# A change to a kernel

A Trainium2 kernel in raw Bass. Each change is traced through the code before it is run; then its result is given, and at the end why.

## The inputs

From the reference program:

~~~python
D_MODEL = 1024
BATCH = 1
SEQ = 512
DEPTH = 1
DEC_BATCH = 8
DEC_SEQ = 8
PAST_LEN = 1024
PAGE_SIZE = 128
HEAD_DIM = 64
MIX_WIDTH = D_MODEL
GROUP_WIDTH = MIX_WIDTH // 4
N_GROUP_HEADS = GROUP_WIDTH // HEAD_DIM
H_RWKV = N_GROUP_HEADS
H_FOX = N_GROUP_HEADS
H_MOBA = N_GROUP_HEADS
H_SB = N_GROUP_HEADS
H_ATT = H_FOX + H_MOBA + H_SB
RWKV_DECAY_RANK = 64
RWKV_A_RANK = 64
RWKV_GATE_RANK = 128
N_RWKV_COLS = 3 * GROUP_WIDTH + RWKV_DECAY_RANK + RWKV_A_RANK + RWKV_GATE_RANK
N_IN = N_RWKV_COLS + 3 * H_ATT * HEAD_DIM + H_FOX
D_FF = 4 * D_MODEL
MOBA_BLOCK = 256
MOBA_TOPK = 3
Q_BLOCK = 128
MOBA_Q_BLOCK = 64
RMS_EPS = 1e-6
RWKV_GN_EPS = 64e-5
RWKV_DECAY_OFFSET = 0.5
FORGET_BIAS = 3.0
POOL_NUM = 5
POOL_DEN = 4
kernel_name = 'hybrid_rwkv7_fox_moba_stickbreaking_step'
~~~

The reference program's inputs, by name, type and shape:

~~~text
x_prompt: float32 [1, 512, 1024]
x_sample: float32 [8, 8, 1024]
cache_kv: float32 [1, 80, 128, 2, 12, 64]
cache_logf: float32 [1, 80, 128, 4]
state_wkv: float32 [1, 8, 4, 64, 64]
state_shift: float32 [1, 8, 1024]
page_table: int32 [8, 8]
attn_norm: float32 [1, 1024]
w_in: float32 [1, 1024, 3332]
rwkv_mu: float32 [1, 1024]
rwkv_w0: float32 [1, 256]
rwkv_w_up: float32 [1, 64, 256]
rwkv_a0: float32 [1, 256]
rwkv_a_up: float32 [1, 64, 256]
rwkv_g_up: float32 [1, 128, 256]
rwkv_k_k: float32 [1, 256]
rwkv_k_a: float32 [1, 256]
rwkv_r_k: float32 [1, 4, 64]
rwkv_gn_w: float32 [1, 256]
rwkv_gn_b: float32 [1, 256]
q_norm: float32 [1, 8, 64]
k_norm: float32 [1, 8, 64]
b_forget: float32 [1, 4]
w_out: float32 [1, 1024, 1024]
mlp_norm: float32 [1, 1024]
w_mlp_up: float32 [1, 1024, 4096]
w_mlp_down: float32 [1, 4096, 1024]
~~~

## The kernel

This version passes the check below. Parts that the changes do not touch are left out, as marked.

~~~python
from contextlib import ExitStack
import numpy as np
import concourse.bass as bass
from concourse import mybir
F32 = mybir.dt.float32
I32 = mybir.dt.int32
F32R = mybir.dt.float32r
ALU = mybir.AluOpType
ACT = mybir.ActivationFunctionType
AX = mybir.AxisListType
D = 1024
SEQ, DB, DT = 512, 8, 8
NS = DB * DT
T = SEQ + NS
PAST, PAGE = 1024, 128
# ... lines 16 to 18 left out
AW = H_ATT * HD
N_RW = 1024
DFF = 4 * D
KT = D // 128
CH = 64
NCH = T // CH
TILES = [(i * 128, 128) for i in range(4)] + [(SEQ, NS)]
# ... lines 26 to 31 left out
KEYS = PAST + NS
# ... lines 33 to 42 left out
N_RC = 2112
S_MASK, S_HB, S_IOTA, S_QBD = 0, 256, 512, 516
N_SC = S_QBD
NG_B = 4
A_FROM = 23
N_W = 3 * 4096 + 64
# ... lines 49 to 59 left out
    rc = np.zeros((128, N_RC), np.float32)
    same = q[:, None] // DT == t[None, :] // DT
    for at, keep in ((R_SU, q[:, None] < t[None, :]), (R_IU, q[:, None] <= t[None, :])):
# ... lines 63 to 88 left out
def build(nc, d, o):
    ctx = ExitStack()
    with ctx:
        def sb(name, shape, dt=F32):
            return ctx.enter_context(nc.sbuf_tensor(name, shape, dt))
        def sem(name):
            return ctx.enter_context(nc.semaphore(name))
        cst = sb("cst", [128, N_CST])
        with ExitStack() as early:
            rcL, prm0, VQL = (early.enter_context(nc.sbuf_tensor(n, shape, dt)) for n, shape, dt in (
                ("rcL", [128, N_RC], F32R), ("prm0", [128, N_PRM], F32), ("VQL", [128, 7680], F32R)))
        rc = sb("rc", [128, N_RC])
        prm = sb("prm", [128, N_PRM])
        VQ = sb("VQ", [128, 7680])
# ... lines 103 to 108 left out
        with ExitStack() as before:
            W, HM, QK, AR = (before.enter_context(nc.sbuf_tensor(n, shape, F32)) for n, shape in (
# ... lines 111 to 115 left out
        WL = sb("WL", [128, 2, 2048], F32R)
        Wraw = sb("Wraw", [128, 2, 2048])
        WH = sb("WH", [128, 2, 2048], F32R)
        h2L = sb("h2L", [128, 8, T], F32R)
        h2H = sb("h2H", [128, 8, T], F32R)
# ... lines 121 to 128 stand in the diff
        mixT = HM
        qT, kT = QK[:, 0:6, :], QK[:, 6:12, :]
        ring = VQ[:, 5 * AW:].rearrange("p (g t c) -> p g t c", g=2, t=5)
        x2 = VQ[:, 0:5 * D].rearrange("p (t c) -> p t c", t=5)
# ... lines 133 to 141 left out
        ARf = AR[:, :, :].rearrange("p a c -> p (a c)")
# ... lines 143 to 197 left out
        NP_ = 3
# ... lines 199 to 217 left out
        Z = [[ARf[:, at2 + x * KEYS:at2 + (x + 1) * KEYS] for x in range(3)], [Zw[:, 0, :], Zw[:, 1, :], X4[:, 0:KEYS]]]
        T1 = ARf[:, at1:at1 + KEYS]
        at3 = at2 + 3 * KEYS
        KTr = [KTw[:, c, :] for c in range(3)] + [ARf[:, at3:at3 + 512]]
        PTr = [ARf[:, a:a + 3 * 128] for a in (at3 + 512, at1 + KEYS, at1 + KEYS + 3 * 128)]
        assert at1 + KEYS + 6 * 128 <= 7 * 2 * T and at3 + 512 + 3 * 128 <= 16 * 2 * T
# ... lines 224 to 231 stand in the diff
        in_resid = sem("in_resid")
# ... lines 233 to 236 left out
        in_lf = sem("in_lf")
# ... lines 238 to 244 stand in the diff
        a_step = sem("a_step")
# ... lines 246 to 324 left out
        ys_ready = sem("ys_ready")
# ... lines 326 to 348 stand in the diff
        o_early = sem("o_early")
# ... lines 350 to 360 left out
        in_raw = [sem(f"in_raw{i}") for i in range(2)]
# ... lines 362 to 364 left out
        w_up = d["w_mlp_up"][0].rearrange("(k p) c -> p k c", p=128)
        w_dn = d["w_mlp_down"][0].rearrange("(k p) c -> p k c", p=128)
        QC = 384
        QH = QC // 2
# ... lines 369 to 380 left out
        def part(whole, i, low):
            cols = P_COLS[i][1]
            at = (i % 2) * (N_W // 2 + 32) + (0 if low else 8 * cols)
# ... lines 384 to 390 left out
        def piece_wait(eng, i):
            eng.wait_ge(in_w[i % 2], 16 * (i // 2 if i % 2 == 0 else i // 2 + 1))
# ... lines 393 to 401 left out
        out_raw = [rc[:, 0:2048], W[:, 64 + 2048:64 + 4096], Wraw[:, 0, :], Wraw[:, 1, :]]
        WRAW = 64 + 4096
# ... lines 404 to 433 stand in the diff
            return ((5, 3), (2, 7), (4, 6), (1, 5), (0, 3))[p][g]
        def o_taken(p):
# ... lines 436 to 443 stand in the diff
        def orows(name, i, c0, c1):
            t0, nr = TILES[i]
            if i < 4:
                return o[name + "_prompt"][t0:t0 + nr, c0:c1]
            return o[name + "_sample"][:, c0:c1]
        def pair(n, width=2 * 288):
            return PS[:, n * 1024:(n + 1) * 1024].rearrange("p (a t) -> p a t", a=2)[:, :, 0:width // 2]
        def page_at(eng, n):
            return bass.ds(eng.value_load(pt_sb[0:1, n:n + 1], min_val=0, max_val=d["cache_kv"].shape[1] - 1), 1)
        def halves(ap):
            return ap.rearrange("p (a t) -> p a t", a=2)
# ... lines 455 to 461 left out
        BY_ACT = {"Vt": (14, 1.0), "KQt": (15, 1.0), "BEt": (17, 1.0), "KEt": (18, 1.0), "T1": (9, 1.0),
# ... lines 463 to 471 left out
        UNITS = [(qt, j) for qt in range(3) for j in range(H_ATT // 2)] + [(3, j) for j in (0, 4, 1, 5, 2, 3)]
# ... lines 473 to 512 left out
        def page_wait(eng, kind, s):
            at = page_slot(kind, s)
            same = [x for x in PAGES[:PAGES.index((kind, s)) + 1] if page_slot(*x) == at]
            eng.wait_ge(in_page[at], 64 * len(same))
        def load_pages(eng, kind, s):
            at = page_slot(kind, s)
# ... lines 519 to 531 left out
            for bb in range(NG_B):
                src = d["cache_kv"][0, homes[bb], :, int(kind == "V"), :, :]
                eng.dma_start(ring4[at][:, bb, :], src.rearrange("n t h c -> (n t) (h c)")).then_inc(in_page[at], 64 // NG_B)
        def load_forgets(eng, first, landed):
            for n in range(first, DB * NPG, 2):
                b, p = divmod(n, NPG)
                eng.dma_start(Call[4 * b:4 * b + 4, p * PAGE:(p + 1) * PAGE],
                              d["logf_t"][page_at(eng, n), :, :].rearrange("n h t -> (n h) t")).then_inc(landed, 16)
# ... lines 540 to 545 left out
        def _(sp):
# ... lines 547 to 551 left out
            def load_piece(i):
                if i >= 2:
                    sp.wait_ge(*piece_used(i - 2))
# ... lines 555 to 567 stand in the diff
            load_piece(1)
            sp.dma_start(rc[:, 0:RC_KEPT], d["rc"][:, 0:RC_KEPT]).then_inc(in_rc, 16)
# ... lines 570 to 574 left out
            sp.dma_start(knorm, d["k_norm"].rearrange("l h d -> l (h d)").to_broadcast([128, 512])).then_inc(in_kn, 16)
# ... lines 576 to 578 left out
            sp.dma_start(rc[:, RC_KEPT:], d["rc"][:, RC_KEPT:]).then_inc(in_rc, 16)
# ... lines 580 to 605 left out
            for t in OUT_TILES:
                sp.dma_start(x2[0:TILES[t][1], t, :], xrows(t)).then_inc(in_resid, 16)
            for q in range(2):
                load_mlp(q)
# ... lines 610 to 619 stand in the diff
            sp.wait_ge(shift_out, 16 * 2)
        @block.gpsimd
        def _(pool):
# ... lines 623 to 625 left out
            for g in (2, 3):
                pool.wait_ge(qk_normed, 5 * (g + 1))
                for i, (t0, nr) in enumerate(TILES):
                    c0 = (g - 2) * QC
                    pool.dma_start(orows("kv", i, c0, c0 + QC), ring[0:nr, g % 2, i, :]).then_inc((k_out, k_out1)[g - 2], 16)
# ... lines 631 to 634 left out
            for i, (t0, nr) in enumerate(TILES):
                pool.dma_start(orows("kv", i, AW, 2 * AW).rearrange("n (h c) -> n h c", h=2),
                               ring[0:nr, :, i, :]).then_inc(stored, 16)
            pool.wait_ge(logf_ready, 1)
            for i, (t0, nr) in enumerate(TILES):
                pool.dma_start(orows("logf", i, 0, 4), logf[0:nr, 4 * i:4 * i + 4]).then_inc(stored, 16)
            pool.wait_ge(rw_done, 1)
            pool.dma_start(o["wkv_prompt"], X4[:, 3648:3776]).then_inc(stored, 16)
            pool.dma_start(o["wkv_sample"], X4[:, 0:1024]).then_inc(stored, 16)
# ... lines 644 to 649 stand in the diff
            pe.wait_ge(in_cst, 16)
            def turn_row(i):
                t0, nr = TILES[i]
# ... lines 653 to 662 left out
            def mm3(out, lhs, rhs, start, stop, skip=False):
                (lH, lL), (rH, rL) = lhs, rhs
                mm(out, lH, rH, start=start, stop=False, skip_group_check=skip)
                mm(out, lH, rL, start=False, stop=False, skip_group_check=skip)
                return mm(out, lL, rH, start=False, stop=stop, skip_group_check=skip)
            def normed(k, t):
                return HR[:, k, t], hL[k // 6][:, k % 6, t]
            def tile(g, t):
# ... lines 671 to 676 left out
                bank = (n % 4) * 512
# ... lines 678 to 1048 left out
            def output(p, i):
# ... lines 1050 to 1058 left out
                wH, wL = four(out_hi[i]), four(out_lo[i])
                for k in range(4):
                    kt = 4 * (i % 2) + k
# ... lines 1062 to 1108 left out
            def turn_normed(p):
# ... lines 1110 to 1121 stand in the diff
            for p in range(1, 5):
# ... lines 1123 to 1128 left out
            def up_part(f, a):
                q = f // 2
# ... lines 1131 to 1137 stand in the diff
                    mm(out, wH[:, k, c], h2L[:, k, t], start=False, stop=False)
                pe.wait_ge(w_lo, q + 1)
                for k in range(KT):
                    last = mm(out, wL[:, k, c], h2H[:, k, t], start=False, stop=(k == KT - 1))
# ... lines 1142 to 1206 stand in the diff
            def link(ins):
                steps[0] += 1
                ins.then_inc(a_step, 1)
                act.wait_ge(a_step, steps[0])
# ... lines 1211 to 1213 left out
            def row_deviation(i):
                t0, nr = TILES[i]
                act.wait_ge(in_x[i], 16)
                f(xs[0:nr, i, :], xin[0:nr, i, :], ACT.Square, accum_out=ssq[0:nr, i:i + 1]).then_inc(squares, 1)
                act.wait_ge(squares, i + 1)
                f(rstd[0:nr, i:i + 1], ssq[0:nr, i:i + 1], ACT.Sqrt, scale=1.0 / D, bias=eps[0:nr]).then_inc(std_ready, 1)
# ... lines 1220 to 1249 left out
            def take(g, t):
# ... lines 1251 to 1257 left out
                bank = (n % 4) * 512
# ... lines 1259 to 1421 left out
            def place_result(g):
# ... lines 1423 to 1425 left out
                for k in range(2):
                    for hf in range(2):
                        rows = slice(64 * hf, 64 * hf + 64)
                        dst = mixT[rows, 2 + k:8:2, c0:c0 + NG_B * DT].rearrange("p x (b q) -> p x b q", b=NG_B)
# ... lines 1430 to 1443 left out
            for what, i in ORDER:
# ... lines 1445 to 1478 left out
                    take_result(i)
# ... lines 1480 to 1500 stand in the diff
            def split_h2(p):
                t0, nr = TILES[OUT_TILES[p]]
                act.wait_ge(h2_f, p + 1)
                f(h2H[:, :, t0:t0 + nr], h2f[:, p % 2, :, 0:nr], ACT.Copy).then_inc(h2_hi, 1)
            split_hi(0)
# ... lines 1506 to 1511 left out
            split_h2(2)
# ... lines 1513 to 1536 stand in the diff
            def link(ins):
                steps[0] += 1
                ins.then_inc(v_step, 1)
                dve.wait_ge(v_step, steps[0])
# ... lines 1541 to 1543 left out
            MUL, ADD, SUB, MAX, MIN = ALU.mult, ALU.add, ALU.subtract, ALU.max, ALU.min
# ... lines 1545 to 2087 left out
            def out_low(i):
                dve.wait_ge(o_hi, i)
                dve.wait_ge(o_ps, OUTS.index((0, 1)) + 1)
                tt(out_lo[i], out_raw[i], out_hi[i].bitcast(F32), SUB).then_inc(o_lo, 1)
# ... lines 2092 to 2095 left out
            dve.wait_ge(in_resid, 16 * 5)
            def add_product(x, bank, nr):
                if nr == 128:
                    return tt(x, x, PS[:, bank * 512:(bank + 1) * 512], ADD)
                tt(x[:, 0:256], x[:, 0:256], PS[0:NS, bank * 512:bank * 512 + 256], ADD)
                return tt(x[:, 256:512], x[:, 256:512], PS[64:64 + NS, bank * 512:bank * 512 + 256], ADD)
            def take_output(n):
                p, g = OUTS[n]
# ... lines 2104 to 2115 stand in the diff
                i = OUT_TILES[p]
                t0, nr = TILES[i]
                dve.wait_ge(x2_std, p + 1)
                link(recip(rstd[:, i:i + 1], rstd[:, i:i + 1]))
# ... lines 2120 to 2126 stand in the diff
                for k in (0, 4):
                    ins = tt(h[:, k:k + 4, :], PS[:, h2_at(p, k):h2_at(p, k) + 512].rearrange("p (k t) -> p k t", k=4)[:, :, 0:nr],
                             prm[:, C_MN + k:C_MN + k + 4].unsqueeze(2).to_broadcast([128, 4, nr]), MUL)
                ins.then_inc(h2_f, 1)
            def h2_low(p):
# ... lines 2132 to 2138 stand in the diff
            split_lo(0)
            scale_rows(0)
            take_output(5)
            split_lo(1)
# ... lines 2143 to 2152 left out
            h2_low(3)
# ... lines 2154 to 2175 stand in the diff
# ... lines 2176 to 2178 left out
    cst, rc, sc, pcst = constants()
# ... lines 2180 to 2193 left out
    arrays.update(cst=cst, rc=rc, sc=sc, pcst=pcst, prm=prm)
# ... lines 2195 to 2212 left out
~~~

## The check

Each version is built for the chip and then run in the instruction-level simulator with its race detector on. The run must end, and the outputs must be finite and agree with the reference within bounds. A version can fail by a data race, a semaphore race, a deadlock, NaN or inf, wrong values, a read of memory that it has not written, or a refusal by the build. The simulator fills memory that was never written with NaN and refuses most reads of bytes that still belong to an earlier tile. The race detector takes semaphore waits and drains, with what follows from them, as order. Queue order serves between TensorE's matmuls and transposes, except in the row-tile case below; on another engine it does not order a compute instruction's write after an earlier compute instruction's read, whatever the distance. It also counts as data races, when nothing orders them, two engines on one PSUM bank and 32-partition quadrant, reads included; two matmuls from different row tiles of one tiling mode into one bank and quadrant; and two Pool instructions in which different Q7 cores both read or both write the same 16 partitions, the cores being counted from each operand's start partition. A wait on an engine's compute instruction covers its earlier compute instructions. Most reads of SBUF or PSUM bytes last written under another tensor's name are refused, padding included.

## Change 1, to the kernel above

~~~diff
--- before.py
+++ after.py
@@ -121,8 +121,12 @@
         with ExitStack() as early:
             usR = early.enter_context(nc.sbuf_tensor("usR", [128, 36 * NS], F32R))
         us = sb("us", [128, 36, NS])
-        uH = sb("uH", [128, 16, T], F32R)
-        uL = sb("uL", [128, 16, T], F32R)
+        with ExitStack() as early:
+            Vf = early.enter_context(nc.sbuf_tensor("Vf", [128, 32, 288], F32))
+        VF = sb("VF", [128, 32, 288], F32R)
+        with ExitStack() as early:
+            Tf = early.enter_context(nc.sbuf_tensor("Tf", [128, 8, 1152], F32))
+        TF = sb("TF", [128, 8, 1152], F32R)
         PS = ctx.enter_context(nc.psum_tensor("PS", [128, 8 * 512], F32))
         ident = cst[:, K_ID:K_ID + 128]
         ones_head = cst[:, K_ONE:K_ONE + 128]
@@ -224,8 +228,24 @@
         Ys = X4[:, 2048 - AW:2048]
         X6 = VQ[:, 5 * D:]
         h2f = X6[:, 0:2048].rearrange("p (r k t) -> p r k t", r=2, k=8)
-        relu = X6[:, 0:2 * T].rearrange("p (r t) -> p r t", r=2)
-        uf = X6[:, 2 * T:4 * T].rearrange("p (r t) -> p r t", r=2)
+        yT = VQ[:, 0:8 * T].rearrange("p (d t) -> p d t", d=8)
+        relu = VQ[:, 8 * T:10 * T].rearrange("p (r t) -> p r t", r=2)
+        crossed = VQ[:, 8 * T + 288:8 * T + 864].rearrange("p (r t) -> p r t", r=2)
+        x2b = ARf[:, 9216:9216 + 5 * D].rearrange("p (t c) -> p t c", t=5)
+        P1c, U2, U3 = (rc[:, n * 288:(n + 1) * 288] for n in range(3))
+        S21 = rc[:, 864:864 + 1024]
+        B11, B21, B22 = range(3)
+        def u_block(p, which, low):
+            n = 6 * p + 2 * which + low
+            if n < 8:
+                return usR[:, n * 288:(n + 1) * 288]
+            if n < 14:
+                return VQL[:, 10 * T + (n - 8) * 288:10 * T + (n - 7) * 288]
+            if n < 22:
+                return (h2H, h2L)[(n - 14) // 4][:, (n - 14) % 4, 288:T]
+            return (WH, WL)[n - 22][:, 1, 1536:1536 + 288]
+        def u_sums(whole, p, low):
+            return whole[:, 8 * p + 4 * low:8 * p + 4 * low + 4, :]
         in_const = sem("in_const")
         in_cst = sem("in_cst")
         in_prm = sem("in_prm")
@@ -238,7 +258,6 @@
         in_lfp = sem("in_lfp")
         in_lora = sem("in_lora")
         in_kn = sem("in_kn")
-        dn_used = sem("dn_used")
         y_stored = sem("y_stored")
         stored = sem("stored")
         v_step = sem("v_step")
@@ -326,23 +345,27 @@
         yt_ps = sem("yt_ps")
         yt_ev = sem("yt_ev")
         o_ps = sem("o_ps")
-        o_ev = sem("o_ev")
+        resid_ev = sem("resid_ev")
         x2_ssq = sem("x2_ssq")
         x2_std = sem("x2_std")
         x2s_ready = sem("x2s_ready")
-        h2_ps = sem("h2_ps")
-        h2_ready = sem("h2_ready")
+        turned = sem("turned")
+        v_split = sem("v_split")
         u_ps = sem("u_ps")
-        u_ev = sem("u_ev")
-        u_relu = sem("u_relu")
+        u_act = sem("u_act")
         u_hi = sem("u_hi")
-        u_lo = sem("u_lo")
+        u_dve = sem("u_dve")
         h2_f = sem("h2_f")
         h2_hi = sem("h2_hi")
         w_hi = sem("w_hi")
         w_lo = sem("w_lo")
-        y_ps = sem("y_ps")
-        y_ready = sem("y_ready")
+        s_sum = sem("s_sum")
+        s_hi = sem("s_hi")
+        s_lo = sem("s_lo")
+        g_ps = sem("g_ps")
+        x2_home = nc.dram_tensor("x2_home", [T, D], F32, kind="Internal").ap()
+        x_copied = sem("x_copied")
+        c_sum = sem("c_sum")
         in_wp = [sem(f"in_wp{i}") for i in range(3)]
         in_wo = [sem(f"in_wo{i}") for i in range(4)]
         in_up = [sem(f"in_up{i}") for i in range(2)]
@@ -404,30 +427,62 @@
         out_lo = [None, WL[:, 0, :]] + [WR[:, WRAW + i * 2048:WRAW + (i + 1) * 2048] for i in range(2)]
         out_hi = [None, WH[:, 1, :], usR[:, 0:2048], WH[:, 0, :]]
         OUT_TILES = (4, 2, 3, 0, 1)
-        mlp = []
-        for half in range(2):
-            mlp += [w_up[:, :, half * 2048 + g * 256:][:, :, 0:256] for g in range(8)]
-            mlp += [w_dn[:, half * 16 + g * 4:half * 16 + g * 4 + 4, n * 512:(n + 1) * 512]
-                    for n in range(2) for g in range(4)]
-        NM = len(mlp)
+        NR = 4
+        N_T = 4
+        NQ = 8 * NR - 4
+        NM = NQ + 4
+        def quad_kind(i):
+            r, x = divmod(i + 4, 8)
+            return ("up" if x < 4 else "down"), r, x % 4
+        def mlp_half(q, h):
+            kind, r, j = quad_kind(q - 4) if q >= 4 else ("up", 0, q)
+            if kind == "up":
+                return w_up[:, 4 * h:4 * h + 4, (4 * r + j) * 256:(4 * r + j + 1) * 256]
+            return w_dn[:, 8 * r + h:8 * r + 8:2, j * 256:(j + 1) * 256]
         FIRST_UP = [(14336, 16384), (4608, 6656)]
         def mlp_place(ring, q):
-            k = 8 if q % 16 < 8 else 4
             if q >= 2:
-                return ring[:, q % 2, :].rearrange("p (k c) -> p k c", k=k)
+                return ring[:, q % 2, :].rearrange("p (k c) -> p k c", k=8)
             at = FIRST_UP[q][int(ring is WH)]
             if ring is Wraw:
                 ap = ARf[:, at:at + 2048]
             else:
-                whole = (uH if at < 9216 else uL)[:, :, :].rearrange("p a t -> p (a t)")
+                whole = (VF if at < 9216 else TF)[:, :, :].rearrange("p a t -> p (a t)")
                 ap = whole[:, at % 9216:at % 9216 + 2048]
-            return ap.rearrange("p (k c) -> p k c", k=k)
-        def mlp_used(q):
-            half, g = divmod(q, 16)
-            if g < 8:
-                return u_ps, 16 * half + 2 * (g + 1)
-            n, g = divmod(g - 8, 4)
-            return (dn_used, 6 * half + 3 * n + g + 1) if g < 3 else (y_ps, 5 * (2 * half + n + 1))
+            return ap.rearrange("p (k c) -> p k c", k=8)
+        def pair_used(i, p):
+            return g_ps, 7 * i + (2, 4, 6, 7)[p]
+        def pair_free(i, p):
+            return pair_used(i - 1, p) if i else (u_ps, 6 + p // 2 * 2)
+        def relu_at(f):
+            return f + f // 2 + 1
+        def squared(n):
+            return 3 * n + 3 if n < 4 else 9 + n
+        def copied(i):
+            return sum(2 - (quad_kind(x)[0] == "down" and quad_kind(x)[1] > 0) for x in range(i))
+        def form(ring, n):
+            return ring[:, n // 4, (n % 4) * 512:(n % 4 + 1) * 512].rearrange("p (k c) -> p k c", k=4)
+        def form_pair(ring, p):
+            return ring[:, p // 2, (p % 2) * 1024:(p % 2 + 1) * 1024].rearrange("p (f k c) -> p f k c", f=2, k=4)
+        def raw_block(q, i, j):
+            return mlp_place(Wraw, q)[:, 4 * j:4 * j + 4, i * 128:(i + 1) * 128]
+        def raw_pair(i, p):
+            if p == 1:
+                return S21.rearrange("p (f k c) -> p f k c", f=2, k=4)
+            return mlp_place(Wraw, i + 4)[:, 2 * p:2 * p + 4, :].rearrange("p k (f c) -> p f k c", f=2)
+        def raw_landed(eng, q):
+            eng.wait_ge(in_raw[q % 2], 32 * (q // 2))
+        def quad_bank(i, n):
+            return 4 * (i % 2) + n
+        def bank288(i, n):
+            return PS[:, quad_bank(i, n) * 512:quad_bank(i, n) * 512 + 288]
+        def pair_no(i):
+            kind, r, j = quad_kind(i)
+            return 4 * r + j
+        def h2_block(whole, j, a):
+            return whole[:, 4 * j:4 * j + 4, a * 288:(a + 1) * 288]
+        def t_block(whole, n):
+            return whole[:, n, :].rearrange("p (k t) -> p k t", k=4)
         OUTS = [(1, 0), (2, 0), (0, 1), (0, 0), (3, 0), (1, 1), (2, 1), (3, 1), (4, 1), (4, 0)]
         MIX = (4, 5, 6, 7, 0, 1, 2, 3)
         def o_bank(p, g):
@@ -436,8 +491,6 @@
             return max(OUTS.index((p, g)) for g in range(2)) + 1
         def h2_at(p, k):
             return ((5, 3), (2, 7), (4, 6), (1, 5), (2, 4))[p][k // 4] * 512 + (k % 4) * 128
-        def y_bank(half, n, t):
-            return (5 * n + t) % 8
         def xrows(i):
             t0, nr = TILES[i]
             return d["x_prompt"][0, t0:t0 + nr, :] if i < 4 else d["x_sample"].rearrange("b t c -> (b t) c")
@@ -555,13 +608,14 @@
                 c0, cols = P_COLS[i]
                 sp.dma_start(piece_raw(i), w_in[:, :, c0:c0 + cols]).then_inc(in_w[i % 2], 16)
             def load_mlp(q):
-                if q >= 4:
+                if q >= 6:
+                    sp.wait_ge(s_lo, N_T + 4 * (q - 5))
+                elif q >= 4:
                     sp.wait_ge(w_hi, q - 1)
                     sp.wait_ge(w_lo, q - 1)
-                    if (q - 2) % 16 >= 8:
-                        sp.wait_ge(*mlp_used(q - 2))
                 landed = in_up[q] if q < 2 else in_raw[q % 2]
-                sp.dma_start(mlp_place(Wraw, q), mlp[q]).then_inc(landed, 16)
+                for h in range(2):
+                    sp.dma_start(mlp_place(Wraw, q)[:, 4 * h:4 * h + 4, :], mlp_half(q, h)).then_inc(landed, 16)
             for n in range(3):
                 cols = slice(n * 128, (n + 1) * 128)
                 sp.dma_start(piece_raw(0)[:, :, cols], w_in[:, :, cols]).then_inc(in_wp[n], 16)
@@ -610,10 +664,20 @@
             sp.wait_ge(o_ps, 10)
             for q in range(2, NM):
                 load_mlp(q)
-            for i, (t0, nr) in enumerate(TILES):
-                sp.wait_ge(y_ready, 16 + i)
-                sp.dma_start(orows("y", i, 0, D), x2[0:nr, i, :]).then_inc(y_stored, 16)
-            sp.wait_ge(y_stored, 16 * 5)
+                if q == 3:
+                    sp.wait_ge(resid_ev, 10)
+                    for i, (t0, nr) in enumerate(TILES):
+                        sp.dma_start(x2_home[t0:t0 + nr, :], x2[0:nr, i, :]).then_inc(y_stored, 16)
+                elif q == NM - 2:
+                    sp.wait_ge(y_stored, 16 * 5)
+                    sp.wait_ge(g_ps, 7 * (NQ - 4))
+                    for i, (t0, nr) in enumerate(TILES):
+                        sp.dma_start(x2b[0:nr, i, :], x2_home[t0:t0 + nr, :]).then_inc(in_resid, 16)
+            for n, i in enumerate((4, 0, 1, 2, 3)):
+                t0, nr = TILES[i]
+                sp.wait_ge(resid_ev, 15 + n)
+                sp.dma_start(orows("y", i, 0, D), x2b[0:nr, i, :]).then_inc(y_stored, 16)
+            sp.wait_ge(y_stored, 16 * 10)
             sp.wait_ge(stored, 16 * (5 + 5 + 2))
             sp.wait_ge(k_out, 16 * 5)
             sp.wait_ge(k_out1, 16 * 5)
@@ -644,6 +708,23 @@
             pool.wait_ge(zn_ps, 2)
             pool.wait_ge(zn_ev, 2)
             pool.dma_start(four(out_raw[0]), w_out_piece(0)).then_inc(in_wo[0], 16)
+            tt = nc.gpsimd.tensor_tensor
+            ADD, SUB = ALU.add, ALU.subtract
+            s1, s2 = S21[:, 512:1024].rearrange("p (k c) -> p k c", k=4), S21[:, 0:512].rearrange("p (k c) -> p k c", k=4)
+            for i in range(NQ):
+                q = i + 4
+                if i:
+                    pool.wait_ge(s_lo, N_T + 4 * i)
+                else:
+                    pool.wait_ge(s_sum, N_T)
+                raw_landed(pool, q)
+                tt(s1, raw_block(q, 1, 0), raw_block(q, 1, 1), ADD).then_inc(s_sum, 1)
+                pool.wait_ge(s_sum, N_T + 4 * i + 1)
+                tt(raw_block(q, 1, 0), raw_block(q, 0, 0), raw_block(q, 1, 0), SUB).then_inc(s_sum, 1)
+                tt(s2, s1, raw_block(q, 0, 0), SUB).then_inc(s_sum, 1)
+                pool.wait_ge(s_sum, N_T + 4 * i + 3)
+                pool.wait_ge(s_lo, N_T + 4 * i + 3)
+                tt(raw_block(q, 0, 1), raw_block(q, 0, 1), s2, SUB).then_inc(s_sum, 1)
         @block.tensor
         def _(pe):
             mm, turn = nc.tensor.matmul, nc.tensor.transpose
@@ -1110,12 +1191,12 @@
                 i = OUT_TILES[p]
                 t0, nr = TILES[i]
                 pe.wait_ge(x2s_ready, p + 1)
-                pe.wait_ge(o_ev, o_taken(p))
+                pe.wait_ge(resid_ev, o_taken(p))
                 if p == 4:
                     pe.wait_ge(h2_f, 3)
                 for k in range(KT):
                     last = turn(PS[:, h2_at(p, k):h2_at(p, k) + nr], xs[0:nr, i, k * 128:(k + 1) * 128], ident[0:nr, 0:nr])
-                last.then_inc(h2_ps, 1)
+                last.then_inc(turned, 1)
             sample_output(1, range(KT))
             sample_output(0, range(2, KT))
             output(3, 1)
@@ -1131,7 +1212,7 @@
                 wH, wL = mlp_place(WH, q), mlp_place(WL, q)
                 c = slice((f % 2) * 128, (f % 2 + 1) * 128)
                 t = slice(a * 288, (a + 1) * 288)
-                out = pair(f)[:, a, :]
+                out = pair(f % 4)[:, a, :]
                 pe.wait_ge(w_hi, q + 1)
                 for k in range(KT):
                     mm(out, wH[:, k, c], h2H[:, k, t], start=(k == 0), stop=False)
@@ -1142,65 +1223,106 @@
                 return last
             for f in range(4):
                 if f == 0:
-                    pe.wait_ge(h2_ready, 3)
+                    pe.wait_ge(v_split, 3)
                     pe.wait_ge(h2_f, 4)
                 elif f == 1:
-                    pe.wait_ge(o_ev, 10)
+                    pe.wait_ge(resid_ev, 10)
                 up_part(f, 1)
                 if f == 1:
                     turn_normed(4)
-            pe.wait_ge(h2_ready, 5)
+            pe.wait_ge(v_split, 5)
             for f in range(4):
                 up_part(f, 0).then_inc(u_ps, 1)
-            for half in range(2):
-                for f in range(0 if half else 4, 16):
-                    q = 16 * half + f // 2
-                    if f % 2 == 0:
-                        pe.wait_ge(w_hi, q + 1)
-                        pe.wait_ge(w_lo, q + 1)
-                    if f >= 4:
-                        pe.wait_ge(u_relu, 16 * half + f - 3)
-                    elif half:
-                        pe.wait_ge(y_ready, 4 + 2 * f)
-                    out = pair((f + half) % 4)
-                    wH, wL = mlp_place(WH, q), mlp_place(WL, q)
-                    c = slice((f % 2) * 128, (f % 2 + 1) * 128)
-                    for k in range(KT):
-                        for a in range(2):
-                            t = slice(a * 288, (a + 1) * 288)
-                            last = mm3(out[:, a, :], (wH[:, k, c], wL[:, k, c]), (h2H[:, k, t], h2L[:, k, t]),
-                                       k == 0, k == KT - 1)
-                    last.then_inc(u_ps, 1)
-                for n in range(2):
-                    for g in range(4):
-                        q = 16 * half + 8 + 4 * n + g
-                        pe.wait_ge(w_hi, q + 1)
-                        pe.wait_ge(w_lo, q + 1)
-                        if n == 0:
-                            if g == 0:
-                                pe.wait_ge(u_relu, 16 * half + 16)
-                            pe.wait_ge(u_hi, 16 * half + 4 * g + 4)
-                            pe.wait_ge(u_lo, 16 * half + 4 * g + 4)
-                        wH, wL = mlp_place(WH, q), mlp_place(WL, q)
-                        for t, (t0, nr) in enumerate(TILES):
-                            if n == 1 and g == 0 and t >= 3:
-                                pe.wait_ge(y_ready, 10 * half + t - 2)
-                            bank = y_bank(half, n, t)
-                            for k in range(4):
-                                kt = 4 * g + k
-                                if t < 4:
-                                    last = mm3(PS[0:nr, bank * 512:(bank + 1) * 512],
-                                               (uH[:, kt, t0:t0 + nr], uL[:, kt, t0:t0 + nr]), (wH[:, k, :], wL[:, k, :]),
-                                               kt == 0, kt == 15)
-                                    continue
-                                for h, rows in enumerate((slice(0, NS), slice(64, 64 + NS))):
-                                    last = mm(PS[rows, bank * 512:bank * 512 + 256], us[:, kt, :],
-                                              mlp_place(Wraw, q)[:, k, h * 256:(h + 1) * 256], start=(kt == 0),
-                                              stop=(kt == 15), skip_group_check=True)
-                            if g == 3:
-                                last.then_inc(y_ps, 1)
-                            elif t == 4:
-                                last.then_inc(dn_used, 1)
+            for a in (1, 0):
+                for f in range(4, 8):
+                    if a:
+                        pe.wait_ge(u_act, relu_at(f - 4))
+                    last = up_part(f, a)
+                    if a == 0:
+                        last.then_inc(u_ps, 1)
+            def quad(i):
+                kind, r, j = quad_kind(i)
+                def product(n, moving, bank, start, ks=range(4)):
+                    wH, wL = form(WH, n), form(WL, n)
+                    out = bank288(i, bank)
+                    for k in ks:
+                        last = mm3(out, (wH[:, k, :], wL[:, k, :]), moving(k), start and k == 0, k == 3, skip=not start or len(ks) < 4)
+                    if 3 in ks:
+                        last.then_inc(g_ps, 1)
+                def plain(jj, a):
+                    if kind == "up":
+                        return lambda k: (h2_block(h2H, jj, a)[:, k, :], h2_block(h2L, jj, a)[:, k, :])
+                    which = {(0, 0): B11, (1, 0): B21, (1, 1): B22}[jj, a]
+                    return lambda k: (u_block(k, which, 0), u_block(k, which, 1))
+                def mixed(n):
+                    if kind == "up":
+                        return lambda k: (t_block(TF, n - 1)[:, k, :], t_block(TF, n + 3)[:, k, :])
+                    return lambda k: (VF[:, 8 * k + n - 1, :], VF[:, 8 * k + 4 + n - 1, :])
+                def forms(p):
+                    pe.wait_ge(s_hi, N_T + 4 * i + p + 1)
+                    pe.wait_ge(s_lo, N_T + 4 * i + p + 1)
+                forms(0)
+                if i < 2:
+                    pe.wait_ge(u_act, relu_at(5 + 2 * i))
+                else:
+                    pe.wait_ge(c_sum, 4 * (i - 1))
+                    pe.wait_ge(x_copied, copied(i - 1))
+                if i == 4:
+                    pe.wait_ge(s_lo, N_T)
+                first = ((0, plain(0, 0), 0), (1, mixed(3), 3), (2, mixed(2), 1), (3, mixed(1), 2))
+                if kind == "down" and j == 0:
+                    pe.wait_ge(u_dve, 3 * (4 * r + 3))
+                    pe.wait_ge(v_split, 5 + 4 * r + 3)
+                    for n, moving, bank in first:
+                        if n == 2:
+                            forms(1)
+                        product(n, moving, bank, True, range(3))
+                    pe.wait_ge(u_dve, 3 * (4 * r + 3) + 2)
+                    for n, moving, bank in first:
+                        if n == 1:
+                            pe.wait_ge(v_split, 5 + 4 * r + 4)
+                        product(n, moving, bank, False, (3,))
+                    pe.wait_ge(u_dve, 3 * (4 * r + 4))
+                else:
+                    for n, moving, bank in first:
+                        if n == 2:
+                            forms(1)
+                        product(n, moving, bank, True)
+                forms(2)
+                pe.wait_ge(x_copied, copied(i) + 1)
+                if i == NQ - 1:
+                    turn_out(0, range(6))
+                    turn_out(1, range(6))
+                product(4, plain(1, 0), 0, False)
+                pe.wait_ge(c_sum, 4 * i + 2)
+                product(5, mixed(4), 3, False)
+                if i == NQ - 1:
+                    turn_out(2, range(6))
+                    turn_out(3, range(6))
+                forms(3)
+                pe.wait_ge(c_sum, 4 * i + 3)
+                product(6, plain(1, 1), 2, False)
+            def y_at(t, k):
+                if t == 4 or k < 6:
+                    return (t % 2 * 2 if t < 4 else 0) * 512 + k * 128
+                return (2 + t // 2) * 512 + t % 2 * 256 + (k - 6) * 128
+            def turn_out(t, ks):
+                t0, nr = TILES[t]
+                if t in (2, 3) and 0 in ks:
+                    pe.wait_ge(resid_ev, 10 + t - 1)
+                elif t == 4:
+                    pe.wait_ge(resid_ev, 13)
+                elif 6 in ks:
+                    pe.wait_ge(resid_ev, 14)
+                for k in ks:
+                    last = turn(PS[0:nr, y_at(t, k):y_at(t, k) + 128], yT[:, k, t0:t0 + nr], ident)
+                last.then_inc(turned, 1)
+            for i in range(NQ):
+                quad(i)
+            pe.wait_ge(c_sum, 4 * NQ)
+            turn_out(4, range(8))
+            for t in range(4):
+                turn_out(t, range(6, 8))
         @block.scalar
         def _(act):
             steps = [0]
@@ -1480,21 +1602,17 @@
                 elif what == "T":
                     place_result(i)
             def split_hi(q):
-                if q >= NM:
-                    return
-                if q >= 4:
-                    act.wait_ge(*mlp_used(q - 2))
                 if q < 2:
-                    act.wait_ge(in_up[q], 16)
+                    act.wait_ge(in_up[q], 32)
                 else:
-                    act.wait_ge(in_raw[q % 2], 16 * (q // 2))
+                    raw_landed(act, q)
                 f(mlp_place(WH, q), mlp_place(Wraw, q), ACT.Copy).then_inc(w_hi, 1)
             split_out(2)
             split_out(3)
             def square_rows(p):
                 i = OUT_TILES[p]
                 t0, nr = TILES[i]
-                act.wait_ge(o_ev, o_taken(p))
+                act.wait_ge(resid_ev, o_taken(p))
                 f(xs[0:nr, i, :], x2[0:nr, i, :], ACT.Square, accum_out=ssq[0:nr, i:i + 1]).then_inc(x2_ssq, 1)
                 act.wait_ge(x2_ssq, p + 1)
                 f(rstd[:, i:i + 1], ssq[:, i:i + 1], ACT.Sqrt, scale=1.0 / D, bias=eps).then_inc(x2_std, 1)
@@ -1513,24 +1631,102 @@
             split_h2(3)
             square_rows(4)
             split_h2(4)
-            for half in range(2):
-                for n in range(16):
-                    m = 16 * half + n
-                    act.wait_ge(u_ps, m + 1)
-                    r, u = relu[:, m % 2, :], uf[:, m % 2, :]
-                    if half and n == 0:
-                        act.wait_ge(y_ps, 10)
-                    f(halves(r), pair((n + half) % 4), ACT.Relu).then_inc(u_relu, 1)
-                    act.wait_ge(u_relu, m + 1)
-                    if m >= 2:
-                        act.wait_ge(u_lo, m - 1)
-                    f(u, r, ACT.Square).then_inc(u_ev, 1)
-                    f(us[:, n, :], r[:, SEQ:T], ACT.Square)
-                    f(uH[:, n, :], r, ACT.Square).then_inc(u_hi, 1)
-                    if n % 2:
-                        split_hi(16 * half + n // 2 + 2)
-                for g in range(8):
-                    split_hi(16 * half + g + 10)
+            def form_hi(i, p):
+                act.wait_ge(*pair_free(i, p))
+                if p == 2:
+                    raw_landed(act, i + 4)
+                else:
+                    act.wait_ge(s_sum, N_T + 4 * i + (2, 3, 0, 4)[p])
+                if p == 3:
+                    ins = f(form(WH, 6), raw_block(i + 4, 0, 1), ACT.Copy)
+                else:
+                    ins = f(form_pair(WH, p), raw_pair(i, p), ACT.Copy)
+                ins.then_inc(s_hi, 1)
+            def high(n, which):
+                src = (relu[:, 0, 0:288], relu[:, 1, 0:288], relu[:, 1, 288:T])[which]
+                f(u_block(n % 4, which, 0), src, ACT.Copy).then_inc(u_hi, 1)
+            def high_sums(n):
+                act.wait_ge(u_dve, 3 * n + 1)
+                f(u_sums(VF, n % 4, 0), u_sums(Vf, n % 4, 1), ACT.Copy).then_inc(u_hi, 1)
+            def copy_p1(i):
+                act.wait_ge(g_ps, 7 * i + 1)
+                if i:
+                    act.wait_ge(c_sum, 4 * (i - 1) + 1)
+                f(P1c, bank288(i, 0), ACT.Copy).then_inc(x_copied, 1)
+            def last_quarter(i):
+                c22 = relu[:, 1, 288:T]
+                act.wait_ge(c_sum, 4 * i + 3)
+                link(f(c22, c22, ACT.Relu))
+                link(f(c22, c22, ACT.Square))
+                high(pair_no(i), B22)
+            def first_quarter(i):
+                kind, r, j = quad_kind(i)
+                act.wait_ge(g_ps, 7 * i + 5)
+                if kind == "down":
+                    f(yT[:, 2 * j, 0:288], bank288(i, 0), ACT.Copy).then_inc(x_copied, 1)
+                    return
+                c11 = relu[:, 0, 0:288]
+                act.wait_ge(u_dve, 3 * pair_no(i))
+                f(c11, bank288(i, 0), ACT.Relu).then_inc(x_copied, 1)
+                act.wait_ge(x_copied, copied(i + 1))
+                link(f(c11, c11, ACT.Square))
+                high(pair_no(i), B11)
+            def crossed_quarters(i):
+                act.wait_ge(c_sum, 4 * i + 4)
+                link(f(crossed, crossed, ACT.Relu))
+                f(crossed, crossed, ACT.Square).then_inc(u_act, 1)
+                act.wait_ge(u_act, squared(pair_no(i)))
+                high(pair_no(i), B21)
+            act.wait_ge(y_stored, 16 * 5)
+            for n in range(8):
+                p = n // 2
+                act.wait_ge(u_ps, n + 1)
+                if p and n % 2 == 0:
+                    act.wait_ge(u_dve, 3 * p)
+                r = relu[:, n % 2, :]
+                f(halves(r), pair(n % 4), ACT.Relu).then_inc(u_act, 1)
+                act.wait_ge(u_act, relu_at(n))
+                if n % 2 == 0:
+                    link(f(r, r, ACT.Square))
+                    if p == 2:
+                        act.wait_ge(s_sum, 1)
+                    high(p, B11)
+                else:
+                    f(r, r, ACT.Square).then_inc(u_act, 1)
+                    act.wait_ge(u_act, squared(p))
+                    high(p, B22)
+                    high(p, B21)
+                    if n < 4:
+                        split_hi(p + 2)
+                    if n == 5:
+                        form_hi(0, 0)
+                        form_hi(0, 1)
+                    high_sums(p)
+                if n == 3:
+                    for x in range(4):
+                        act.wait_ge(s_sum, x + 1)
+                        f(t_block(TF, x), t_block(Tf, (6, 5, 6, 7)[x]), ACT.Copy).then_inc(s_hi, 1)
+            form_hi(0, 2)
+            for i in range(NQ):
+                kind, r, j = quad_kind(i)
+                was_up = i > 0 and quad_kind(i - 1)[0] == "up"
+                if was_up:
+                    crossed_quarters(i - 1)
+                copy_p1(i)
+                if was_up and kind == "down":
+                    high_sums(pair_no(i - 1))
+                form_hi(i, 3)
+                if was_up and kind == "up":
+                    high_sums(pair_no(i - 1))
+                if i < NQ - 1:
+                    form_hi(i + 1, 0)
+                    form_hi(i + 1, 1)
+                if kind == "up":
+                    last_quarter(i)
+                if kind == "up" or r == 0:
+                    first_quarter(i)
+                if i < NQ - 1:
+                    form_hi(i + 1, 2)
         @block.vector
         def _(dve):
             steps = [0]
@@ -2104,12 +2300,8 @@
                 t = OUT_TILES[p]
                 t0, nr = TILES[t]
                 dve.wait_ge(o_ps, n + 1)
-                add_product(x2[0:nr, t, g * 512:(g + 1) * 512], o_bank(p, g), nr).then_inc(o_ev, 1)
+                add_product(x2[0:nr, t, g * 512:(g + 1) * 512], o_bank(p, g), nr).then_inc(resid_ev, 1)
             def split_lo(q):
-                if q >= NM:
-                    return
-                if q >= 4:
-                    dve.wait_ge(*mlp_used(q - 2))
                 dve.wait_ge(w_hi, q + 1)
                 tt(mlp_place(WL, q), mlp_place(Wraw, q), mlp_place(WH, q).bitcast(F32), SUB).then_inc(w_lo, 1)
             def scale_rows(p):
@@ -2120,7 +2312,7 @@
                 ts(xs[0:nr, i, :], x2[0:nr, i, :], rstd[0:nr, i:i + 1], None, MUL).then_inc(x2s_ready, 1)
             def take_h2(p):
                 t0, nr = TILES[OUT_TILES[p]]
-                dve.wait_ge(h2_ps, p + 1)
+                dve.wait_ge(turned, p + 1)
                 h = h2f[:, p % 2, :, 0:nr]
                 if p >= 2:
                     dve.wait_ge(h2_hi, p - 1)
@@ -2132,7 +2324,7 @@
                 t0, nr = TILES[OUT_TILES[p]]
                 h = h2f[:, p % 2, :, 0:nr]
                 dve.wait_ge(h2_hi, p + 1)
-                tt(h2L[:, :, t0:t0 + nr], h, h2H[:, :, t0:t0 + nr].bitcast(F32), SUB).then_inc(h2_ready, 1)
+                tt(h2L[:, :, t0:t0 + nr], h, h2H[:, :, t0:t0 + nr].bitcast(F32), SUB).then_inc(v_split, 1)
             for n in range(4):
                 take_output(n)
             take_output(4)
@@ -2154,22 +2346,153 @@
             scale_rows(4)
             take_h2(4)
             h2_low(4)
-            for half in range(2):
-                for n in range(16):
-                    m = 16 * half + n
-                    dve.wait_ge(u_hi, m + 1)
-                    tt(uL[:, n, :], uf[:, m % 2, :], uH[:, n, :].bitcast(F32), SUB).then_inc(u_lo, 1)
-                    if n % 2:
-                        split_lo(16 * half + n // 2 + 2)
-                for n in range(2):
-                    for g in range(3):
-                        split_lo(16 * half + 10 + 4 * n + g)
-                    for t, (t0, nr) in enumerate(TILES):
-                        dve.wait_ge(y_ps, 10 * half + 5 * n + t + 1)
-                        x = x2[0:nr, t, n * 512:(n + 1) * 512]
-                        bank = y_bank(half, n, t)
-                        add_product(x, bank, nr).then_inc(y_ready, 1)
-                    split_lo(16 * half + 13 + 4 * n)
+            def h2_raw(n, j, a):
+                return tt(t_block(Tf, n), h2_block(h2H, j, a).bitcast(F32), h2_block(h2L, j, a).bitcast(F32), ADD)
+            def t_diff(n, x, y):
+                return tt(t_block(Tf, n), t_block(Tf, x), t_block(Tf, y), SUB)
+            def t_low(n, x):
+                dve.wait_ge(s_hi, n)
+                tt(t_block(TF, n + 3), t_block(Tf, x), t_block(TF, n - 1).bitcast(F32), SUB).then_inc(s_lo, 1)
+            def turn_forms(n):
+                if n == 1:
+                    link(h2_raw(3, 0, 1))
+                    link(h2_raw(7, 0, 0))
+                    t_diff(6, 3, 7).then_inc(s_sum, 1)
+                    dve.wait_ge(s_sum, 1)
+                    t_low(1, 6)
+                elif n == 2:
+                    link(h2_raw(7, 1, 1))
+                    t_diff(5, 7, 6).then_inc(s_sum, 1)
+                    dve.wait_ge(s_sum, 2)
+                elif n == 3:
+                    t_diff(6, 7, 3).then_inc(s_sum, 1)
+                    dve.wait_ge(s_sum, 3)
+                    link(h2_raw(3, 1, 0))
+                    t_low(3, 6)
+                else:
+                    t_diff(7, 3, 5).then_inc(s_sum, 1)
+                    dve.wait_ge(s_sum, 4)
+                    t_low(2, 5)
+                    t_low(4, 7)
+            def form_lo(i, p):
+                dve.wait_ge(s_hi, N_T + 4 * i + p + 1)
+                if p == 3:
+                    ins = tt(form(WL, 6), raw_block(i + 4, 0, 1), form(WH, 6).bitcast(F32), SUB)
+                else:
+                    ins = tt(form_pair(WL, p), raw_pair(i, p), form_pair(WH, p).bitcast(F32), SUB)
+                ins.then_inc(s_lo, 1)
+            def sum_u(n):
+                r0a, r0b, r1a, r1b = (relu[:, r, c:c + 288] for r in range(2) for c in (0, 288))
+                t1, t2, t3, t4 = (Vf[:, 8 * (n % 4) + 4 + x, :] for x in range(4))
+                dve.wait_ge(u_act, squared(n))
+                link(tt(t1, r0b, r0a, SUB))
+                link(tt(t2, r1b, t1, SUB))
+                link(tt(t3, r1b, r0b, SUB))
+                tt(t4, r1a, t2, SUB).then_inc(u_dve, 1)
+            def low(n, which):
+                src = (relu[:, 0, 0:288], relu[:, 1, 0:288], relu[:, 1, 288:T])[which]
+                return tt(u_block(n % 4, which, 1), src, u_block(n % 4, which, 0).bitcast(F32), SUB)
+            def low_ends(n):
+                dve.wait_ge(u_hi, 4 * n + 2)
+                link(low(n, B11))
+                low(n, B22).then_inc(u_dve, 1)
+            def low_crossed(n):
+                dve.wait_ge(u_hi, 4 * n + 3)
+                low(n, B21).then_inc(u_dve, 1)
+            def low_sums(n):
+                dve.wait_ge(u_hi, 4 * n + 4)
+                p = n % 4
+                tt(u_sums(VF, p, 1), u_sums(Vf, p, 1), u_sums(VF, p, 0).bitcast(F32), SUB).then_inc(v_split, 1)
+            def partial_sums(i):
+                kind, r, j = quad_kind(i)
+                dve.wait_ge(x_copied, copied(i) + 1)
+                dve.wait_ge(g_ps, 7 * i + 3)
+                if i:
+                    dve.wait_ge(c_sum, 4 * i)
+                tt(U2, bank288(i, 1), P1c, ADD).then_inc(c_sum, 1)
+                dve.wait_ge(c_sum, 4 * i + 1)
+                tt(U3, bank288(i, 3), U2, ADD).then_inc(c_sum, 1)
+                dve.wait_ge(c_sum, 4 * i + 2)
+                dst = relu[:, 1, 288:T] if kind == "up" else yT[:, 2 * j + 1, 288:T]
+                if kind == "up":
+                    dve.wait_ge(u_hi, 4 * pair_no(i))
+                elif r:
+                    link(tt(dst, dst, U3, ADD))
+                dve.wait_ge(g_ps, 7 * i + 4)
+                tt(dst, bank288(i, 2), U3 if kind == "up" or not r else dst, ADD).then_inc(c_sum, 1)
+                if kind == "down" and r:
+                    both = yT[:, 2 * j:2 * j + 2, :].rearrange("p d t -> p (d t)")[:, 288:864].rearrange("p (r t) -> p r t", r=2)
+                    link(tt(both, both, U2.unsqueeze(1).to_broadcast([128, 2, 288]), ADD))
+            def first_sum(i):
+                kind, r, j = quad_kind(i)
+                y = yT[:, 2 * j, 0:288]
+                dve.wait_ge(g_ps, 7 * i + 5)
+                link(tt(y, y, bank288(i, 0), ADD))
+            def crossed_sums(i):
+                kind, r, j = quad_kind(i)
+                dve.wait_ge(g_ps, 7 * i + 7)
+                b = quad_bank(i, 2)
+                src = PS[:, b * 512:(b + 2) * 512].rearrange("p (r t) -> p r t", r=2)[:, :, 0:288]
+                dst, more = crossed, U2.unsqueeze(1).to_broadcast([128, 2, 288])
+                if kind == "down":
+                    dst = yT[:, 2 * j:2 * j + 2, :].rearrange("p d t -> p (d t)")[:, 288:864].rearrange("p (r t) -> p r t", r=2)
+                    if r:
+                        more = dst
+                tt(dst, src, more, ADD).then_inc(c_sum, 1)
+            def take_out(n, t, ks):
+                t0, nr = TILES[t]
+                if n == 0:
+                    dve.wait_ge(in_resid, 16 * 10)
+                dve.wait_ge(turned, 5 + n + 1)
+                x = x2b[0:nr, t, ks[0] * 128:(ks[-1] + 1) * 128]
+                at = (t % 2 * 2 if t < 4 else 0) * 512 if ks[0] == 0 else (2 + t // 2) * 512 + t % 2 * 256
+                tt(x, x, PS[0:nr, at:at + len(ks) * 128], ADD).then_inc(resid_ev, 1)
+            for p in range(4):
+                sum_u(p)
+                low_ends(p)
+                low_crossed(p)
+                if p < 2:
+                    split_lo(p + 2)
+                if p == 2:
+                    form_lo(0, 0)
+                    form_lo(0, 1)
+                low_sums(p)
+                if p == 1:
+                    for n in range(1, 5):
+                        turn_forms(n)
+            form_lo(0, 2)
+            for i in range(NQ):
+                kind, r, j = quad_kind(i)
+                if i:
+                    crossed_sums(i - 1)
+                was_up = i > 0 and quad_kind(i - 1)[0] == "up"
+                if i > 1 and quad_kind(i - 2)[0] == "up" and was_up:
+                    low_sums(pair_no(i - 2))
+                if was_up and kind == "down":
+                    sum_u(pair_no(i - 1))
+                    low_ends(pair_no(i - 1))
+                    low_sums(pair_no(i - 1))
+                    low_crossed(pair_no(i - 1))
+                form_lo(i, 3)
+                if was_up and kind == "up":
+                    sum_u(pair_no(i - 1))
+                    low_ends(pair_no(i - 1))
+                    low_crossed(pair_no(i - 1))
+                partial_sums(i)
+                if i == NQ - 1:
+                    take_out(0, 0, range(6))
+                    take_out(1, 1, range(6))
+                if kind == "down" and r:
+                    first_sum(i)
+                if i < NQ - 1:
+                    for p in range(3):
+                        form_lo(i + 1, p)
+            take_out(2, 2, range(6))
+            take_out(3, 3, range(6))
+            crossed_sums(NQ - 1)
+            take_out(4, 4, range(8))
+            for t in range(4):
+                take_out(5 + t, t, range(6, 8))
 def _channels(a, n):
     return np.ascontiguousarray(np.asarray(a).reshape(n, 128).T)
 def kernel(**inputs):
~~~

### Trace

1. The hunks in order.
 - Allocation: `uH`, `uL` become the overlaid pairs `Vf`/`VF` and `Tf`/`TF`, each 9216 columns.
 - Views: `yT`, `relu`, `crossed` in VQ; `x2b` in ARf; `P1c`, `U2`, `U3`, `S21` in rc; `u_block` over usR, VQL, h2H/h2L and spare WH/WL.
 - Semaphores: `o_ev` becomes `resid_ev`, `h2_ps` becomes `turned`, `h2_ready` becomes `v_split`; new are `s_sum`, `s_hi`, `s_lo`, `g_ps`, `c_sum`, `x_copied`, `u_act`, `u_dve`. DRAM `x2_home` is added.
 - Helpers: 28 "quads" (`NQ = 8 * NR - 4`), 32 weight pieces, `quad_bank(i, n) = 4 * (i % 2) + n`.
 - SP: halved weight loads, x2 saved and restored, outputs from `x2b`. Pool: four weight sums per quad.
 - PE: seven products per quad (a Strassen-Winograd scheme), then `turn_out`. ACT and DVE: forms, partial sums, final adds.

2. Overlays. VF is 32*288 = 9216 and TF is 8*1152 = 9216, as uH was (16*576). First pieces: q=0 has WL at TF 5120 and WH at TF 7168; q=1 has VF 4608 and 6656. `sum_u(0)` writes Vf 1152:2304 and `sum_u(1)` 3456:4608, clear of q=1. `sum_u(2)` starts at 4608, but waits `squared(2)`, after u_ps 6, so f=2,3 are done. `high_sums` and `low_sums` read Vf where DVE wrote Vf, and PE reads VF where VF was written. Closed.

3. `turn_forms`. Tf3=B12, Tf7=B11, Tf6=T1 (s_sum 1); Tf7=B22, Tf5=B22-T1 (2); Tf6=B22-B12 (3) after `t_low(1, 6)` had waited s_hi 1; Tf3=B21; Tf7=B21-T2 (4). ACT writes TF3 only after s_sum 4, when DVE has read Tf3. The in-place lows follow s_hi 3, 2 and 4. Does ACT at n=3 deadlock with DVE? It issues `high_sums(1)` before waiting s_sum 1, and that is what DVE's `low_sums(1)` needs. Closed.

4. Counters at the start. u_act: relu 1, relu 2, square 3, relu 4, relu 5, square 6, agreeing with `relu_at(f)` and `squared(n)`. u_hi gains 4 per pair, u_dve 3. Does `relu[:, n % 2]` at n=2 overwrite values still read? `act.wait_ge(u_dve, 3 * p)` covers `low_crossed(0)`, which itself waited u_hi 3. `u_block` n=14..21 overwrites `h2[0:4, 288:T]`: up_part a=1 of f=4..7 all precede u_ps 5, and the T-forms have read it (s_sum 4). Later plain products use only blocks (0,0) and (1,1). Closed.

5. Weights. Loads give 32 per piece, `32 * (q // 2)` is right, and q >= 6 waits `N_T + 4 * (q - 5)`, all lows of quad q-6. Pool: op 2 waits op 1, op 4 waits op 3 and s_lo +3, so forms 4 and 5 have left `raw_block(q,0,1)`. All operands start at partition 0 in SBUF, so each core stays on its own 16 partitions. Pool's next iteration waits every low of the last. Closed.

6. Algebra. Forms are A11, S3, S2, S1, A12, A22, S4. Bank 0 takes P1 then P2; bank 3 P7 then the product with T4; bank 1 P6; bank 2 P5 then P3. U2 = bank 1 + P1, U3 = bank 3 + U2, C22 = bank 2 + U3, crossed = banks 2,3 + U2. The second products wait x_copied, `c_sum 4i+2` and `4i+3`, so each intermediate value is read first. Accumulating later without start is sound by the Trainium skill's page on PSUM: the columns' bits remain set, and engine reads do not change them. Closed.

7. Bank reuse, middle trip i=10 (banks 0..3, last used by quad 8). `pe.wait_ge(c_sum, 4 * (i - 1))` = 36, the fourth increment of quad 8, `crossed_sums(8)`. Its `first_sum` is earlier on DVE. Closed for the ordinary trip: quad i is cleared only against quad i-2.

8. Round boundary i=8. PE takes k=0..2 after u_dve 21 and v_split 12, then k=3 after u_dve 23 (`low_ends(7)`); product 0 lets ACT's `copy_p1(8)` pass, then `high_sums(7)`, then DVE `low_sums(7)` to v_split 13, then `low_crossed` to 24. DVE issues them in that order, so no cycle.

9. Save and restore. SP stores x2 at q=3 after resid_ev 10. ACT waits `y_stored` 80 before writing relu. `x2b` loads after y_stored 80 and g_ps 7*24, when no up quad is left to read TF. in_resid 160 = 80 + 80. Closed.

10. The last trip, i=27 (down, r=3, j=3, banks 4..7). Before product 4, PE runs `turn_out(0, range(6))` and `turn_out(1, range(6))`. Those read `yT[:, k, t0:t0 + nr]` for k=0..5, and write PS at `(t % 2 * 2) * 512 + k * 128`: banks 0,1 for t=0, banks 2,3 for t=1. Banks 0..3 are quad 26's. Who uses them last? `crossed_sums(26)` reads banks 2 and 3 and writes the crossed part of `yT[4:6]`, which includes `yT[5, 0:288]`. It supplies c_sum 4*26+4 = 108. Does PE wait for 108 first?

11. PE's waits up to there. Quad 26 ends with `c_sum 4*26+3` = 107. Quad 27: `c_sum 4 * 26` = 104; forms(0..2), meaning s_lo and s_hi up to N_T+108+3; `x_copied copied(27)+1`. In `turn_out` with t=0 or 1 and ks=range(6), none of the three branches fires, so no wait is added. No direct wait reaches 108.

12. Transitive routes. DVE: `form_lo(27, p)` for p=0..2 is issued at the end of iteration 26, while `crossed_sums(26)` opens iteration 27, so s_lo covers only earlier work. ACT: `form_hi(27, 2)` waits g_ps 7*26+6; `copy_p1(27)` waits g_ps 7*27+1 and c_sum 105. Quad 26 is "down", so ACT's `crossed_quarters`, which would wait c_sum 108, does not run. Pool for i=27 waits s_lo N_T+108 (`form_lo(26, 3)`), then N_T+111, both earlier. SP's piece 31 waits s_lo N_T+104. No route orders `crossed_sums(26)` before the two `turn_out` calls.

13. Consequence. PE's transpose for t=0 at k=5 reads `yT[5, 0:128]`, unordered with DVE's write of it. For t=1, PE writes banks 2,3, unordered with DVE's read. The four products of quad 27 in between give DVE time, so values may well be right, but elapsed time is not order. The Trainium skill's PSUM page also makes a concurrent PE write and DVE read of one bank and quadrant a collision.

14. The tail. `turn_out(2)` and `(3)` wait resid_ev 11 and 12; `c_sum 4*NQ` precedes `turn_out(4)` with resid_ev 13; the 6..8 columns wait 14. DVE's `turned` counts 6.. agree with `take_out`. Only the early pair lacks its wait.

15. Weighing. Everything through quad 26 closes, and no cycle appeared. The missing order between `crossed_sums(26)` and `turn_out(0)`/`turn_out(1)` exists on every schedule, in SBUF (yT) and PSUM (banks 2,3). The forecast is a data race reported near the end of the MLP.

Verdict before the run: it fails with a data race (chance of passing: 10 in 100).

### Result

The version failed with a data race.

~~~text
RaceCondition: Single-core race (core 0)
READ(VQ) without proper synchronization with prior op WRITE(VQ) which is DVE instruction #1118, but this READ is only synchronized with DVE instructions through #1117.
Prior Instruction I-15296 : DVE TensorTensor wait:S[g_ps]>=189 out=[dt.float32@VQ_set+2592:[[7680, 128], [1, 576]]] in=[dt.float32@PS_set+1024:[[4096, 128], [512, 2], [1, 288]], dt.float32@VQ_set+2592:[[7680, 128], [1, 576]]] op=AluOpType.add  update:S[c_sum]++1
Current Instruction I-11275 :  PE Matmult out=[dt.float32@PS_set+640:[[4096, 128], [1, 128]]] in=[dt.float32@cst_set:[[580, 128], [1, 128]], dt.float32@VQ_set+2880:[[7680, 128], [1, 128]]] start_tensor_calc=True stop_tensor_calc=True is_transpose=True tile_size=(128, 128) tile_position=(0, 0)  update:S[turned]++1
~~~

## Trying a fix

Steps 10 to 13 found it: g_ps>=189 is crossed_sums(26), VQ+2592 is yT[4, 288:], and PE's read at VQ+2880 is yT[5, 0:128]. PE needs c_sum 108. Also, take_out(5) and take_out(7) read banks 2 and 3 while the next tile's transposes write there.

~~~diff
--- before.py
+++ after.py
@@ -1292,4 +1292,5 @@
                 pe.wait_ge(x_copied, copied(i) + 1)
                 if i == NQ - 1:
+                    pe.wait_ge(c_sum, 4 * i)
                     turn_out(0, range(6))
                     turn_out(1, range(6))
@@ -2444,5 +2445,5 @@
                 if n == 0:
                     dve.wait_ge(in_resid, 16 * 10)
-                dve.wait_ge(turned, 5 + n + 1)
+                dve.wait_ge(turned, 6 + n + (n % 2 if n > 4 else 0))
                 x = x2b[0:nr, t, ks[0] * 128:(ks[-1] + 1) * 128]
                 at = (t % 2 * 2 if t < 4 else 0) * 512 if ks[0] == 0 else (2 + t // 2) * 512 + t % 2 * 256
~~~

At i=27 the wait is for 108, which crossed_sums(26) supplies from products already issued, so both yT and banks 2, 3 are ordered without a cycle. The last four take_out calls wait turned 12, 12, 14, 14; PE's final transposes need only resid_ev 14, given before them. No count or space changes. What remains is a fault in left-out lines or one that the first report hid. Chance of passing: 84 in 100.

The patched version passed the check.

The pass confirms the missing `c_sum` order. Only the failing run reported that fault, and the two hunks were not tested apart, so the `turned` hunk is not proven; the patched version was not run on a chip. Both hunks add needed order. They give up the overlap of `crossed_sums(26)` with the first transposes, and of `take_out(5)` and `take_out(7)` with the next tile's. "Need only resid_ev 14" is false: `c_sum` 112 and `resid_ev` 13 come first.

## Why change 1 failed

A bank-reuse wait that reaches back two quads does not serve the early transposes of rows 0 to 5 of `yT`, which need the previous quad's last add. Before the change no transpose read the results, and PE reused the results' banks behind `y_ready`.

In the tail, tiles 0 and 1 share bank 2, and 2 and 3 share bank 3: a read of the first must follow the second's write or come before it.

A run on a chip can go wrong: the Trainium skill's overview calls unsynced access by two engines a real hazard, and its PSUM page makes a PE write beside a DVE read of one bank and quadrant an error. Not run there.

The trace in hindsight. The trace's forecast was right. Steps 10 to 13 decided it. The message bears out their race on `yT`; no run reported the one on banks 2 and 3, which rests on the printed code.

Step 14 is false: "Only the early pair lacks its wait". Within the tail, `take_out(5, 0, ...)` waits `turned` 11 and reads bank 2, while `turn_out(1, range(6, 8))` writes bank 2 with nothing between. The patched version makes that read wait for `turned` 12, and the one of bank 3 for 14. No run reported this fault.

Step 2 is false in "`sum_u(2)` starts at 4608": its first row is 8*2 + 4 = 20, so 20*288 = 5760; 4608 is where `high_sums(2)` starts. The closing wait still holds.

Step 4 is false in "Later plain products use only blocks (0,0) and (1,1)": product 4 takes `plain(1, 0)`, which in an up quad is block (1,0) of h2. Its conclusion holds, because no later plain product takes block (0,1), the one overwritten.

Step 9 takes the sharing of bytes between ARf and TF from left-out allocations.

To carry over. When a read of finished results is placed before the loop's closing wait, check that it is ordered, directly or through other waits, after the last write of the rows it reads and the last use of the banks it overwrites. In the tail, check each bank shared by successive transposes against the DVE read of the first.
